# Splitting the look-ahead matmuls that run during the last row norms: three banks by token halves, the fourth at full width

A Trainium2 kernel in Tile, reviewed for correctness before it was run.

## The reference

~~~python
import jax, jax.numpy as jnp
from jax import lax
import numpy as np
D_MODEL = 1024
BATCH = 1
SEQ = 512
DEPTH = 1
D_MIX = D_MODEL
D_HGRN = D_MIX // 2
N_HGRN_HEADS = 4
HGRN_HEAD_DIM = D_HGRN // N_HGRN_HEADS
D_CONV = D_MIX - D_HGRN
N_CONV_GROUPS = 8
CONV_WIDTH = 31
D_FF = 2816
CHUNK = 64
ALPHA = (2.0 * DEPTH) ** 0.25
BETA = (8.0 * DEPTH) ** -0.25
LN_EPS = 1e-5
RMS_EPS = 1e-6
D_IN = 4 * D_HGRN + 2 * D_CONV
kernel_name = 'hgrn2_conformer_conv_hybrid_deepnorm'
def layer_norm(x, g, b):
    xf = x.astype(jnp.float32)
    mu = jnp.mean(xf, axis=-1, keepdims=True)
    var = jnp.mean(jnp.square(xf - mu), axis=-1, keepdims=True)
    y = (xf - mu) * lax.rsqrt(var + LN_EPS) * g.astype(jnp.float32) + b.astype(jnp.float32)
    return y.astype(x.dtype)
def swiglu(x, w_gate, w_up, w_down):
    return (jax.nn.silu(x @ w_gate) * (x @ w_up)) @ w_down
def hgrn2_chunkwise(q, k, v, log_f):
    B, T, H, dk = q.shape
    dv = v.shape[-1]
    n = T // CHUNK
    def to_chunks(a):
        a = a.astype(jnp.float32)
        return a.reshape(B, n, CHUNK, H, a.shape[-1]).transpose(1, 0, 3, 2, 4)
    qc, kc, vc, gc = to_chunks(q), to_chunks(k), to_chunks(v), to_chunks(log_f)
    causal = jnp.tril(jnp.ones((CHUNK, CHUNK), dtype=bool))[:, :, None]
    def step(S, inp):
        qi, ki, vi, gi = inp
        b = jnp.cumsum(gi, axis=-2)
        diff = b[..., :, None, :] - b[..., None, :, :]
        decay = jnp.exp(jnp.where(causal, diff, -jnp.inf))
        scores = jnp.einsum('bhtk,bhsk,bhtsk->bhts', qi, ki, decay)
        o_intra = jnp.einsum('bhts,bhsv->bhtv', scores, vi)
        o_inter = jnp.einsum('bhtk,bhkv->bhtv', qi * jnp.exp(b), S)
        b_last = b[..., -1:, :]
        S_new = S * jnp.exp(b_last[..., 0, :])[..., None] + jnp.einsum(
            'bhsk,bhsv->bhkv', ki * jnp.exp(b_last - b), vi)
        return S_new, o_intra + o_inter
    S0 = jnp.zeros((B, H, dk, dv), jnp.float32)
    _, o = lax.scan(step, S0, (qc, kc, vc, gc))
    return o.transpose(1, 0, 3, 2, 4).reshape(B, T, H * dv)
def setup_inputs(seed: int = 0) -> dict:
    key = jax.random.key(seed)
    ks = jax.random.split(key, 24)
    L = DEPTH
    def normal(k, shape, scale):
        return scale * jax.random.normal(k, shape, jnp.float32)
    return {
        'x': normal(ks[0], (BATCH, SEQ, D_MODEL), 1.0),
        'ffn1_w_gate': normal(ks[1], (L, D_MODEL, D_FF), D_MODEL ** -0.5),
        'ffn1_w_up': normal(ks[2], (L, D_MODEL, D_FF), D_MODEL ** -0.5),
        'ffn1_w_down': normal(ks[3], (L, D_FF, D_MODEL), BETA * D_FF ** -0.5),
        'ln1_g': 1.0 + normal(ks[4], (L, D_MODEL), 0.02),
        'ln1_b': normal(ks[5], (L, D_MODEL), 0.02),
        'w_in': normal(ks[6], (L, D_MODEL, D_IN), D_MODEL ** -0.5),
        'lb_logits': normal(ks[7], (L + 1, D_HGRN), 0.1),
        'hgrn_norm_g': 1.0 + normal(ks[8], (L, D_HGRN), 0.02),
        'conv_w': normal(ks[9], (L, CONV_WIDTH, 1, D_CONV), CONV_WIDTH ** -0.5),
        'conv_b': normal(ks[10], (L, D_CONV), 0.02),
        'conv_ln_g': 1.0 + normal(ks[11], (L, D_CONV), 0.02),
        'conv_ln_b': normal(ks[12], (L, D_CONV), 0.02),
        'w_out': normal(ks[13], (L, D_MIX, D_MODEL), BETA * D_MIX ** -0.5),
        'ln2_g': 1.0 + normal(ks[14], (L, D_MODEL), 0.02),
        'ln2_b': normal(ks[15], (L, D_MODEL), 0.02),
        'ffn2_w_gate': normal(ks[16], (L, D_MODEL, D_FF), D_MODEL ** -0.5),
        'ffn2_w_up': normal(ks[17], (L, D_MODEL, D_FF), D_MODEL ** -0.5),
        'ffn2_w_down': normal(ks[18], (L, D_FF, D_MODEL), BETA * D_FF ** -0.5),
        'ln3_g': 1.0 + normal(ks[19], (L, D_MODEL), 0.02),
        'ln3_b': normal(ks[20], (L, D_MODEL), 0.02),
    }
def reference(x, ffn1_w_gate, ffn1_w_up, ffn1_w_down, ln1_g, ln1_b, w_in, lb_logits,
              hgrn_norm_g, conv_w, conv_b, conv_ln_g, conv_ln_b, w_out, ln2_g, ln2_b,
              ffn2_w_gate, ffn2_w_up, ffn2_w_down, ln3_g, ln3_b):
    B, T, _ = x.shape
    lower_bounds = jnp.cumsum(jax.nn.softmax(lb_logits.astype(jnp.float32), axis=0), axis=0)
    for l in range(DEPTH):
        x = layer_norm(ALPHA * x + 0.5 * swiglu(x, ffn1_w_gate[l], ffn1_w_up[l], ffn1_w_down[l]),
                       ln1_g[l], ln1_b[l])
        proj = x @ w_in[l]
        q, f_raw, i_val, g_out, conv_val, conv_gate = jnp.split(
            proj, [D_HGRN, 2 * D_HGRN, 3 * D_HGRN, 4 * D_HGRN, 4 * D_HGRN + D_CONV], axis=-1)
        lb = lower_bounds[l]
        f = lb + (1.0 - lb) * jax.nn.sigmoid(f_raw.astype(jnp.float32))
        k = 1.0 - f
        log_f = jnp.log(f)
        def heads(a):
            return a.reshape(B, T, N_HGRN_HEADS, HGRN_HEAD_DIM)
        o = hgrn2_chunkwise(heads(q), heads(k), heads(i_val), heads(log_f))
        oh = o.reshape(B, T, N_HGRN_HEADS, HGRN_HEAD_DIM)
        oh = oh * lax.rsqrt(jnp.mean(jnp.square(oh), axis=-1, keepdims=True) + RMS_EPS)
        o_a = (oh.reshape(B, T, D_HGRN) * hgrn_norm_g[l].astype(jnp.float32)
               * jax.nn.sigmoid(g_out.astype(jnp.float32))).astype(x.dtype)
        u = conv_val * jax.nn.sigmoid(conv_gate)
        c = lax.conv_general_dilated(
            u, conv_w[l], window_strides=(1,), padding=[(CONV_WIDTH - 1, 0)],
            dimension_numbers=('NWC', 'WIO', 'NWC'), feature_group_count=D_CONV) + conv_b[l]
        o_b = jax.nn.silu(layer_norm(c, conv_ln_g[l], conv_ln_b[l]))
        mix = jnp.concatenate([o_a, o_b], axis=-1) @ w_out[l]
        x = layer_norm(ALPHA * x + mix, ln2_g[l], ln2_b[l])
        x = layer_norm(ALPHA * x + 0.5 * swiglu(x, ffn2_w_gate[l], ffn2_w_up[l], ffn2_w_down[l]),
                       ln3_g[l], ln3_b[l])
    return x
_first_inputs = setup_inputs
def setup_inputs(seed=0):
    import zlib
    import numpy as np
    out = dict(_first_inputs(seed))
    spreads = {}
    factors = {'ln1_g': 2.702,
     'lb_logits': 3.186,
     'hgrn_norm_g': 47.264,
     'conv_b': 6.686,
     'conv_ln_g': 38.674,
     'conv_ln_b': 38.649,
     'ln2_g': 2.838,
     'ln2_b': 2.844,
     'ln3_g': 8.046,
     'ln3_b': 8.36,
     'ln1_b': 4.415}
    for name, (base, spread) in spreads.items():
        noise = np.random.default_rng([zlib.crc32(name.encode()), seed]).standard_normal(out[name].shape)
        drawn = base * np.exp(spread * noise) if base else spread * noise
        out[name] = __import__('jax').numpy.asarray(drawn.astype(out[name].dtype))
    for name, factor in factors.items():
        out[name] = (out[name] * factor).astype(out[name].dtype)
    return out
_narrow_inputs = setup_inputs
def setup_inputs(seed=0):
    out = dict(_narrow_inputs(seed))
    wider = {'hgrn_norm_g': 4.28, 'conv_ln_g': 4.29, 'conv_ln_b': 4.29, 'ln3_g': 3.2, 'ln3_b': 3.19}
    for name, times in wider.items():
        mean = out[name].mean()
        out[name] = (mean + times * (out[name] - mean)).astype(out[name].dtype)
    return out
_drawn_inputs = setup_inputs
def setup_inputs(seed=0):
    import zlib
    import numpy as np
    out = dict(_drawn_inputs(seed))
    spreads = {}
    factors = {}
    for name, (base, spread) in spreads.items():
        noise = np.random.default_rng([zlib.crc32(name.encode()), seed]).standard_normal(out[name].shape)
        drawn = base * np.exp(spread * noise) if base else spread * noise
        out[name] = __import__('jax').numpy.asarray(drawn.astype(out[name].dtype))
    for name, factor in factors.items():
        out[name] = (out[name] * factor).astype(out[name].dtype)
    return out
~~~

## The kernel before

This version passed the check below.

Parts that the change does not touch are left out, as marked.

~~~python
from collections import deque
from itertools import chain
import concourse.bass as bass
import concourse.tile as tile
from concourse import mybir
from concourse._compat import with_exitstack
from concourse.masks import make_identity
F32 = mybir.dt.float32
BF16 = mybir.dt.bfloat16
F32R = mybir.dt.float32r
U8 = mybir.dt.uint8
AF = mybir.ActivationFunctionType
ALU = mybir.AluOpType
PSUM = bass.MemoryType.PSUM
P = 128
T = 512
D = 1024
FF = 2816
NT = T // P
NK = D // P
NF = FF // P
NP = NF // 2
PLAIN = ((0, 0), (0, 1), (1, 0))
H = T // 2
NH = 4
NC = 4
CW = 31
ALPHA = 2.0 ** 0.25
LN_EPS = 1e-5
RMS_EPS = 1e-6
MASKED = (1, 2, 4, 8)
COPIED = (16, 32, 64)
V_LB, V_CB, V_CG, V_CBB, V_CW = 0, 8, 12, 16, 20
V_N = V_CW + NC * CW
PE = mybir.EngineType.PE
SLOTS, AHEAD = 6, 4
PAIR_BANKS, FFN_ACCS = (((0, 2), (1, 3)), ((4, 6), (5, 7))), ((4, 5, 6, 7), (0, 1, 2, 3))
MM3, IDLE = 0.65, (2.6, 1.9)
IDLE_RUNS = 9
NORM_WAITS = (1.3, 6.2)
@with_exitstack
def decoder_layer(ctx, tc, x_tok, x_q, w_first, vec, bcast, ng, w_gu1, w_d1, w_i, w_g, w_col, w_o, w_gu2, w_d2, out):
    nc = tc.nc
    const = ctx.enter_context(tc.tile_pool(name="const", bufs=1))
    act = ctx.enter_context(tc.tile_pool(name="act", bufs=1))
    parts = ctx.enter_context(tc.tile_pool(name="parts", bufs=SLOTS))
    raws = ctx.enter_context(tc.tile_pool(name="raws", bufs=2))
    small = ctx.enter_context(tc.tile_pool(name="small", bufs=4))
    banks = ctx.enter_context(tc.tile_pool(name="banks", bufs=1, space=PSUM))
    def bank(i, *shape):
        return banks.tile([P, *(shape or (512,))], F32, tag=f"bank{i}", name=f"bank{i}")
    def cast(hi, raw):
        nc.scalar.copy(hi, raw)
    def rest(lo, raw, hi, engine=nc.vector):
        n = raw.shape[-1]
        step = n // 4 if engine is nc.gpsimd else n
        for j in range(0, n, step):
            sl = slice(j, j + step)
            engine.tensor_tensor(lo[..., sl], raw[..., sl], hi.bitcast(F32)[..., sl], op=ALU.subtract)
    def split(raw, hi, lo, lo_engine):
        cast(hi, raw)
        rest(lo, raw, hi, lo_engine)
    def pair_of_parts():
        return (parts.tile([P, 1024], F32R, tag="whi", name="whi"), parts.tile([P, 1024], F32R, tag="wlo", name="wlo"))
    def fetch(src, shape, lo_engine):
        raw = raws.tile([P, 1024], F32, tag="raw", name="raw")
        hi, lo = pair_of_parts()
        nc.sync.dma_start(out=raw, in_=src)
        split(raw, hi, lo, lo_engine)
        a, b = shape
        return hi.rearrange("p (a b) -> p a b", a=a), lo.rearrange("p (a b) -> p a b", a=a)
    class Quad:
        def __init__(self, src):
            self.src, self.of = src, {}
            self.raw = raws.tile([P, 4, 512], F32, tag="raw", name="raw")
        def load(self, *sl):
            nc.sync.dma_start(out=self.raw[:, slice(*sl), :], in_=self.src[:, slice(*sl), :])
        def both(self, names, value):
            hi, lo = (t.rearrange("p (a b) -> p a b", a=2) for t in pair_of_parts())
            split(value, hi, lo, nc.vector)
            self.name(names, hi, lo)
        def name(self, names, hi, lo):
            for i, n in enumerate(names):
                self.of[n] = tuple(t[:, i, :].rearrange("p (k m) -> p k m", k=4) for t in (hi, lo))
        def plain(self):
            self.both(("b11", "b12"), self.raw[:, 0:2, :])
            self.both(("b22", "b21"), self.raw[:, 2:4, :])
        def pieces(self):
            raw = self.raw.rearrange("p a (b c) -> p (a b) c", c=2 * P)
            hi, lo = zip(*(pair_of_parts() for _ in range(2)))
            hi, lo = ([t.rearrange("p (a b) -> p a b", a=2) for t in ts] for ts in (hi, lo))
            for names, h, l in zip((("b11", "b12"), ("b21", "b22")), hi, lo):
                self.name(names, h, l)
            def load(half, a, b):
                rows = slice(4 * half + a, 4 * half + b)
                nc.sync.dma_start(out=raw[:, rows, :], in_=self.src[:, rows, :])
            def step(half, a, b):
                r = raw[:, 4 * half + a:4 * half + b, :].rearrange("p k (a m) -> p a k m", a=2)
                split(r, *(t[half][:, :, a * P:b * P].rearrange("p a (k m) -> p a k m", m=P) for t in (hi, lo)),
                      nc.vector)
            return load, step
        def seven(self):
            self.both(("b11", "b21"), self.raw[:, 0:4:3, :])
            self.inner()
        def inner(self):
            raw = self.raw
            t13 = raws.tile([P, 2, 512], F32, tag="t13", name="t13", bufs=1)
            nc.vector.tensor_tensor(t13, raw[:, 1:3, :], raw[:, 0:2, :], op=ALU.subtract)
            self.both(("t1", "t3"), t13)
            hi = parts.tile([P, 1, 512], F32R, tag="w2hi", name="w2hi", bufs=2)
            lo = parts.tile([P, 1, 512], F32R, tag="w2lo", name="w2lo", bufs=2)
            split(raw[:, 2:3, :], hi, lo, nc.vector)
            self.name(("b22",), hi, lo)
            nc.vector.tensor_tensor(raw[:, 1, :], raw[:, 2, :], t13[:, 0, :], op=ALU.subtract)
            nc.vector.tensor_tensor(raw[:, 0, :], raw[:, 3, :], raw[:, 1, :], op=ALU.subtract)
            self.both(("t4", "t2"), raw[:, 0:2, :])
    todo, ready = deque(), deque()
    def ahead(n):
        while todo and sum(r[0] for r in ready) < n:
            what, *args = todo.popleft()
            if what == "unit":
                ready.append([1, fetch(*args)])
            else:
                q = Quad(*args)
                q.load(0, 4)
                getattr(q, what)()
                ready.append([3 if what == "seven" else 2, q.of])
    def plan(srcs, shape, lo_engine):
        todo.extend(("unit", s, shape, lo_engine) for s in srcs)
    def plan_quads(src, first):
        todo.extend(("plain" if (f, s) in PLAIN else "seven", src[f, s]) for f in range(first, NP) for s in range(2))
    def unit_now():
        return ready.popleft()[1]
    def unit():
        ahead(1 + AHEAD)
        return unit_now()
    tok, ch = (2, 512), (NK, P)
    plan_quads(w_gu1, 1)
    plan([w_d1[h, u] for h in range(2) for u in range(NP)], tok, nc.vector)
    plan([w_col[n] for n in (8, 9, 10, 11)], ch, nc.vector)
    plan([w_col[n] for n in (0, 4, 1, 5, 12, 13, 14, 15)], ch, nc.gpsimd)
    plan([w_i[u] for u in range(4)], tok, nc.gpsimd)
    plan([w_col[n] for n in (2, 6, 3, 7)], ch, nc.gpsimd)
    plan([w_g[u] for u in range(4)], tok, nc.gpsimd)
    plan([w_o[0, u] for u in (2, 3)], tok, nc.gpsimd)
    plan([w_o[0, u] for u in (0, 1)] + [w_o[1, u] for u in (2, 3, 0, 1)], tok, nc.vector)
    plan_quads(w_gu2, 0)
    plan([w_d2[h, u] for h in range(2) for u in range(NP)], tok, nc.vector)
    def mm3(ps, lh, ll, rh, rl, first, last, **kw):
        nc.tensor.matmul(ps, lhsT=lh, rhs=rh, start=first, stop=False, **kw)
        nc.tensor.matmul(ps, lhsT=lh, rhs=rl, start=False, stop=False, **kw)
        nc.tensor.matmul(ps, lhsT=ll, rhs=rh, start=False, stop=last, **kw)
    def slot(tag, shape, dtype, name):
        return act.tile([P, *shape], dtype, tag=tag, name=name)
    xres = [act.tile([P, D], F32, name=f"xres{i}") for i in range(NT)]
    ident = const.tile([P, P], F32, name="ident")
    negh = const.tile([P, 1], F32, name="negh")
    vecs = const.tile([P, V_N], F32, name="vecs")
    lb = const.tile([P, NH], F32, name="lb")
    oml = const.tile([P, NH], F32, name="oml")
    masks = const.tile([P, len(MASKED), P], U8, name="masks")
# ... lines 162 to 166 left out
    def rstd_of(square, eps, n):
        r = small.tile([P, n], F32, tag=f"rstd{n}", name="rstd")
# ... lines 169 to 171 left out
    def plain_operand():
        return (slot("xa0", (NK, T), F32R, "xh"), slot("xa1", (NK, T), F32R, "xl"))
    class Halves:
        def __init__(self):
# ... lines 176 to 181 left out
            self.of = {n: (t[0][:, i], t[1][:, i]) for n, (t, i) in at.items()}
        def rows(self, k, kk=slice(None)):
            return [t[:, 1:3, kk] if k else t[:, 0:4:3, kk] for t in self.parts]
        def quarter(self, t, k):
# ... lines 186 to 200 left out
    def transposed(i, b):
        xh, xl = operand
        for half in range(2):
            ps = bank(b + half, 4, P)
            for j in range(4):
                k = 4 * half + j
                nc.tensor.transpose(ps[:, j, :], xres[i][:, k * P:(k + 1) * P], ident)
            h = xh[:, 4 * half:4 * half + 4, i * P:(i + 1) * P]
            l = xl[:, 4 * half:4 * half + 4, i * P:(i + 1) * P]
            nc.scalar.copy(h, ps)
            nc.vector.tensor_tensor(l, ps, h.bitcast(F32), op=ALU.subtract)
    def transposed_halves(i, b):
        x = operand[0]
        t, sl = i // 2, slice(i % 2 * P, (i % 2 + 1) * P)
        for half in range(2):
            ps = bank(b + half, 4, P)
            for j in range(4):
                k = 4 * half + j
                nc.tensor.transpose(ps[:, j, :], xres[i][:, k * P:(k + 1) * P], ident)
            h, l = (y[:, :, sl] for y in x.of[f"a{t + 1}{half + 1}"])
            nc.scalar.copy(h, ps)
            nc.vector.tensor_tensor(l, ps, h.bitcast(F32), op=ALU.subtract)
            nc.scalar.copy(x.quarter(t, half)[:, :, sl], ps)
        if i == NT - 1:
            x.sums()
    def run(steps):
        for _ in steps:
            pass
    def weave(main, fill):
        owed = 0.0
        for idle in main:
            owed += idle
            while owed > 0.0:
                t = next(fill, None)
                if t is None:
                    owed = 0.0
                    break
                owed -= t
    def rows_out(ks, per, lhs, accs, factor, late, finish, follow=(), before=lambda u: None, then=lambda: None):
        n_units = len(ks) // per
        stats = [small.tile([P, n, 6], F32, tag=f"stats{n}", name="stats") for n in [2] * (NT - 1) + [4]]
        def part(ps, u, hi, lo, i, cols=slice(0, 512), fresh=False):
            for j in range(per):
                n = per * u + j
                h, l = lhs(ks[n])
                mm3(ps, h[:, i * P:(i + 1) * P], l[:, i * P:(i + 1) * P],
                    hi[:, j, cols], lo[:, j, cols], n == 0 or fresh and j == 0, n == len(ks) - 1)
        def add(ps, i, a, b, last=True):
            z = xres[i][:, a:b]
            nc.vector.scalar_tensor_tensor(z, ps, factor, z, op0=ALU.mult, op1=ALU.add)
            n = 256 if i == NT - 1 else 512
            for c in range(a, b, n) if last else ():
                nc.vector.bn_stats(stats[i][:, c // n, :], xres[i][:, c:c + n])
        def norm(i):
            gain, bias = gb
            mv = small.tile([P, 2], F32, tag="mv", name="mv")
            nc.vector.bn_aggr(mv, stats[i])
            r = rstd_of(mv[:, 1:2], LN_EPS / ALPHA ** 2, 1)
            for c in range(2):
                s = slice(c * 512, (c + 1) * 512)
                nc.vector.scalar_tensor_tensor(xres[i][:, s], xres[i][:, s], mv[:, 0:1], gain[:, s],
                                               op0=ALU.subtract, op1=ALU.mult)
            for c in range(2):
                s = slice(c * 512, (c + 1) * 512)
                nc.vector.scalar_tensor_tensor(xres[i][:, s], xres[i][:, s], r, bias[:, s],
                                               op0=ALU.mult, op1=ALU.add)
        acc = [bank(b) for b in accs[0]]
        with tc.manual_schedule(engines={PE}):
            for u in range(n_units):
                before(u)
                hi, lo = unit()
                for i in range(NT):
                    part(acc[i], u, hi, lo, i)
        for i in range(NT):
            add(acc[i], i, 0, 512)
        acc = [bank(b) for b in accs[1]]
        for u in range(n_units - late):
            hi, lo = unit()
            for i in range(NT):
                part(acc[i], u, hi, lo, i)
        then()
        ahead(late)
        kept = [(u, *unit_now()) for u in range(n_units - late, n_units)]
        ahead(SLOTS - late)
        with tc.manual_schedule(engines={PE}):
            left = deque()
            for i in range(NT):
                for n, (u, hi, lo) in enumerate(kept if i < NT - 1 else kept[:-1]):
                    part(acc[i], u, hi, lo, i)
                    if n == 0 and i >= 2 and left:
                        left.popleft()()
                if i < NT - 1:
                    add(acc[i], i, 512, 1024)
                else:
                    part(acc[i][:, 0:256], *kept[-1], i, slice(0, 256))
                    add(acc[i][:, 256:512], i, 768, 1024, False)
                    add(acc[i][:, 0:256], i, 512, 768)
                    ps = bank(accs[1][i - 1], 256)
                    part(ps, *kept[-1], i, slice(256, 512), True)
                    ahead(SLOTS)
                    add(ps, i, 768, 1024)
                norm(i)
                left.append(finish(i))
            follow = iter(follow)
            for wait in NORM_WAITS:
                while wait > 0.0 and (t := next(follow, None)) is not None:
                    wait -= t
                left.popleft()()
            run(follow)
    def four_halved(pp, banks):
        ahead(4)
        us = [unit_now() for _ in range(4)]
        xh, xl = operand
        pp.extend(bank(b) for b in banks)
        for t in range(2):
            sl = slice(256 * t, 256 * (t + 1))
            for ps, (hi, lo) in zip(pp, us):
                for k in range(NK):
                    mm3(ps[:, sl], hi[:, k, :], lo[:, k, :], xh[:, k, sl], xl[:, k, sl], k == 0, k == NK - 1)
                    yield MM3 / 2
        ahead(AHEAD)
    SEVEN = {"p1": ("a11", "b11"), "p2": ("a12", "b21"), "p3": ("s4", "b22"), "p4": ("a22", "t4"),
             "p5": ("s1", "t1"), "p6": ("s2", "t2"), "p7": ("s3", "t3")}
    def product(ps, x, w, n, first=True):
        xn, wn = SEVEN[n]
        (xh, xl), (wh, wl) = x.of[xn], w[wn]
        for k in range(4):
            for j, (l, r) in enumerate(((wh, xh), (wh, xl), (wl, xh))):
                nc.tensor.matmul(ps, lhsT=l[:, k, :], rhs=r[:, k, :], start=first and k == 0 and j == 0,
                                 stop=k == 3 and j == 2, skip_group_check=True)
            yield MM3 / 2
    class Pair:
        def __init__(self, bb, work):
            self.a, self.b = (bank(i, 2, H) for i in bb)
            self.work = work
        def steps(self, x, w, ns):
            a, b, work = self.a, self.b, self.work
            for n in ns:
                ps = {"p1": a[:, 0], "p2": a[:, 0], "p6": a[:, 1],
                      "p7": b[:, 0], "p4": b[:, 0], "p5": b[:, 1], "p3": b[:, 1]}[n]
                yield from product(ps, x, w, n, n in ("p1", "p5", "p6", "p7"))
                if n in ("p1", "p7", "p5"):
                    nc.scalar.copy(work[:, {"p1": 0, "p7": 1, "p5": 2}[n]], ps)
                    if n == "p5":
                        nc.vector.tensor_tensor(work[:, 1], work[:, 1], work[:, 2], op=ALU.add)
                elif n == "p6":
                    nc.vector.tensor_tensor(work[:, 0], a[:, 1], work[:, 0], op=ALU.add)
                    nc.vector.tensor_tensor(work[:, 3], work[:, 0], work[:, 1], op=ALU.add)
        def sums(self):
            u = self.work[:, 0]
            twice = bass.AP(tensor=u.tensor, offset=u.offset, ap=[list(u.ap[0]), [0, 2], [1, H]])
            nc.vector.tensor_tensor(self.work[:, 1:3], self.b, twice, op=ALU.add)
    USUAL, LAST = ("p7", "p1", "p4", "p5", "p2", "p6", "p3"), ("p1", "p7", "p2", "p4", "p5", "p6", "p3")
    def work_tile():
        return small.tile([P, 4, H], F32, tag="work", name="work", bufs=2)
    def tile_parts(w, l, k):
        return (t[:, k % 4, :] for t in w[f"b{k // 4 + 1}{l + 1}"])
    def plain(banks, x, ws):
        for ps, (w, l) in zip(banks, ((w, l) for w in ws for l in range(2))):
            for k in range(NK):
                xh, xl = x.rows(k // 4, k % 4)
                mm3(ps, *tile_parts(w, l, k), xh, xl, k == 0, k == NK - 1)
                yield MM3
    def begin(begun, x, banks):
        ahead(4)
        ws = [unit_now() for _ in range(2)]
        begun.extend(bank(i, 2, H) for i in banks)
        for t in range(2):
            for ps, (w, l) in zip(begun, ((w, l) for w in ws for l in range(2))):
                for k in range(NK):
                    xh, xl = x.of[f"a{t + 1}{k // 4 + 1}"]
                    mm3(ps[:, t], *tile_parts(w, l, k), xh[:, k % 4], xl[:, k % 4], k == 0, k == NK - 1)
                    yield MM3 / 2
        ahead(AHEAD)
    def ffn(x, begun, gb_i, finish, follow=(), then=lambda: None, later=lambda: None):
        with tc.tile_pool(name="ffn", bufs=1) as fp:
            slots = ["h2", "h3", "v", "c", "h4", "h5"]
            hs = []
            def eight(i, shape, dtype, name):
                if slots[i] in ("v", "c"):
                    return slot(slots[i], shape, dtype, name)
                return fp.tile([P, *shape], dtype, tag=slots[i], name=name)
            def h_of(f):
                if f % 2 == 0:
                    hs.append(eight(f // 2, (1 if f == NP - 1 else 2, 4, H), F32, "h"))
                return hs[f // 2][:, f % 2]
            h = []
            def gate_up(s, pr):
                g = h[-1]
                pr.sums()
                if s == 0:
                    nc.scalar.activation(g[:, 0], pr.a[:, 0], AF.Silu)
                    nc.scalar.activation(g[:, 1:4], pr.work[:, 1:4], AF.Silu)
                else:
                    nc.vector.tensor_tensor(g[:, 0], pr.a[:, 0], g[:, 0], op=ALU.mult)
                    nc.vector.tensor_tensor(g[:, 1:4], g[:, 1:4], pr.work[:, 1:4], op=ALU.mult)
            def plain_gate_up(s, banks):
                g = h[-1].rearrange("p (l t) c -> p l t c", l=2)
                for l in range(2):
                    if s == 0:
                        nc.scalar.activation(g[:, l], banks[l], AF.Silu)
                    else:
                        nc.vector.tensor_tensor(g[:, l], banks[l], g[:, l], op=ALU.mult)
            with tc.manual_schedule(engines={PE}):
                h.append(h_of(0))
                for s in range(2):
                    plain_gate_up(s, begun[2 * s:2 * s + 2])
                first = True
                for f in range(1, NP):
                    h.append(h_of(f))
                    for s in range(2):
                        ahead(3)
                        w = unit_now()
                        ahead(3)
                        bb = PAIR_BANKS[f % 2][s]
                        if (f, s) in PLAIN:
                            got = [bank(i, 2, H) for i in bb]
                            run(plain(got, x, [w]))
                            plain_gate_up(s, got)
                            continue
                        pr = Pair(bb, work_tile() if s else h[f])
                        for n in USUAL if f < NP - 1 else LAST:
                            run(pr.steps(x, w, (n,)))
                            if first and n == "p1":
                                x.last_sum()
                                first = False
                        gate_up(s, pr)
            places, hp = {}, {}
            def place(f):
                if f == 0:
                    return (small.tile([P, 1024], F32R, tag="work", name="hh", bufs=2),
                            raws.tile([P, 1024], F32R, tag="t13", name="hl", bufs=1))
                if f <= 4:
                    if f % 2:
                        places[f] = slot(f"xa{f // 2}", (2, 2, 1024), F32R, "hp")
                        t = places[f][:, 0]
                    else:
                        t = places[f - 1][:, 1]
                elif f <= 6:
                    t = slot(f"xb{f - 5}", (2, 1024), F32R, "hp")
                else:
                    t = eight(f - 7, (2, 1024), F32R, "hp")
                return (t[:, 0], t[:, 1])
            def parts_of(f):
                hp[f] = place(f)
                split(h[f].rearrange("p a b -> p (a b)"), *hp[f], nc.vector)
            def before(u):
                if u == 0:
                    parts_of(0)
                if u + 1 < NP:
                    parts_of(u + 1)
                if u == 2:
                    later()
                if u + 1 == NP - 1:
                    load_gb(gb_i, fp.tile([P, 2, D], F32, tag="h4", name="gb"))
            def lhs(n):
                f, l = divmod(n, 2)
                return tuple(y[:, l * T:(l + 1) * T] for y in hp[f])
            rows_out(range(NF), 2, lhs, FFN_ACCS, 0.5 / ALPHA, 4, finish, follow, before, then)
    x1 = Halves()
    with tc.tile_pool(name="first", bufs=1) as fst:
        one = fst.tile([P, 1], F32, name="one")
        nc.vector.memset(one, 0.0)
        nc.scalar.activation(one, one, AF.Exp)
        idle = fst.tile([P, T], BF16, name="idle")
        nc.vector.memset(idle, 0.0)
        ps = bank(7)
        for _ in range(IDLE_RUNS):
            nc.tensor.matmul(ps, lhsT=idle[:, 0:P], rhs=idle, start=True, stop=True)
        pieces = [Quad(w_first[s]) for s in range(2)]
        w0 = [q.of for q in pieces]
        pieces = [q.pieces() for q in pieces]
        for half, a, b in ((0, 0, 1), (0, 1, 2), (0, 2, 3), (0, 3, 4), (1, 0, 2), (1, 2, 4)):
            raw = x1.raw[half][:, a:b]
            nc.sync.dma_start(out=raw, in_=x_q[half, :, a:b])
            for load, _ in pieces:
                load(half, a, b)
            xh, xl = x1.rows(half, slice(a, b))
            split(raw.rearrange("p k t c -> p t k c"), xh, xl, nc.vector)
            for _, step in pieces:
                step(half, a, b)
        begun = [bank(i, 2, H) for i in range(4)]
        for k in range(NK):
            xh, xl = x1.rows(k // 4, k % 4)
            for ps, (w, l) in zip(begun, ((w, l) for w in w0 for l in range(2))):
                mm3(ps, *tile_parts(w, l, k), xh, xl, k == 0, k == NK - 1)
        ahead(2)
        x1.sums()
# ... lines 489 to 493 left out
        mx = fst.tile([P, NH], F32, name="mx")
        e = fst.tile([P, 2, NH], F32, name="e")
# ... lines 496 to 503 left out
    def make_masks():
        scratch = small.tile([P, 4, H], F32, tag="work", name="mf", bufs=2).rearrange("p a b -> p (a b)")
# ... lines 506 to 530 left out
    def lazily(make, *args):
        yield from make(*args)
    conv_first = []
    def next_operand(make):
        operand[:] = make()
    ffn(x1, begun, 0, after(transposed, 4), four_halved(conv_first, (6, 7, 0, 1)),
        lambda: next_operand(plain_operand), later)
    xh, xl = operand
    with tc.tile_pool(name="mix", bufs=1) as mp:
        fq = mp.tile([P, NH, T], F32, name="fq")
        m0, m1 = (slot(f"xb{i}", (3072,), F32, f"m{i}") for i in range(2))
        qk = [m0[:, 0:2048].rearrange("p (a h t) -> p a h t", a=2, h=2), mp.tile([P, 2, 2, T], F32, name="qk1")]
# ... lines 543 to 547 left out
        ngb = parts.tile([P, 512], F32, tag="w2lo", name="ngb", bufs=2)
        diag = [parts.tile([P, NT, P], F32, tag="w2hi", name=f"diag{i}", bufs=2) for i in range(2)]
        totals = raws.tile([P, 2, 512], F32, tag="t13", name="totals", bufs=1)
        ss = mp.tile([P, NH, NT], F32, name="ss")
# ... lines 552 to 556 left out
        def next_bank():
            turn[0] ^= 1
            return bank(6 + turn[0])
        def rows(evac):
            ahead(4)
            us = [unit_now() for _ in range(4)]
            for i in range(NT):
                ps = next_bank()
                for u, (hi, lo) in enumerate(us):
                    for j in range(2):
                        k = 2 * u + j
                        mm3(ps, xh[:, k, i * P:(i + 1) * P], xl[:, k, i * P:(i + 1) * P],
                            hi[:, j, :], lo[:, j, :], k == 0, k == NK - 1)
                        yield MM3
                if i == NT - 1:
                    ahead(AHEAD)
                evac(i, ps)
        def cols(evac):
            hi, lo = unit()
            ps = next_bank()
            for k in range(NK):
                mm3(ps, hi[:, k, :], lo[:, k, :], xh[:, k, :], xl[:, k, :], k == 0, k == NK - 1)
                yield MM3
            evac(ps)
        def value(i, ps):
# ... lines 582 to 585 left out
        def forget_query(h):
            def forget(ps):
                s = small.tile([P, T], F32, tag="work", name="sg", bufs=2)
# ... lines 589 to 592 left out
            def query(ps):
                p2 = ps.rearrange("p (t two) -> p t two", two=2)
                nc.scalar.copy(qk[h // 2][:, 0, h % 2, :].rearrange("p (t two) -> p t two", two=2)[:, :, 0], p2[:, :, 0])
                if h % 2 == 0:
                    odd.append(mp.tile([P, 2, NT, 2, 64], F32, tag="odd", name="odd"))
                nc.scalar.copy(odd[-1][:, h % 2, :, 0, :], p2[:, :, 1].rearrange("p (g t) -> p g t", g=NT))
            return chain(cols(forget), cols(query))
        us, odd = {}, []
        def gate_of(n, pg):
            s = small.tile([P, T], F32, tag="work", name="sg", bufs=2)
            nc.scalar.activation(s, pg, AF.Sigmoid)
            us[n] = mp.tile([P, T + CW - 1], F32, tag=f"u{n}", name="u")
            nc.gpsimd.memset(us[n][:, 0:CW - 1], 0.0)
            return s
        def value_of(n, s, pv):
            nc.vector.tensor_tensor(us[n][:, CW - 1:], pv, s, op=ALU.mult)
        def gated(n):
            got = []
            yield from cols(lambda ps: got.append(gate_of(n, ps)))
            yield from cols(lambda ps: value_of(n, got[0], ps))
        def convolve(ns):
            accs = {n: bank(2 + n % 2) for n in ns}
            for n in ns:
                nc.scalar.activation(accs[n], us[n][:, 0:T], AF.Identity, bias=vecs[:, V_CB + n:V_CB + n + 1],
                                     scale=vecs[:, V_CW + n * CW:V_CW + n * CW + 1])
            for j in range(1, CW):
                for n in ns:
                    w = V_CW + n * CW + j
                    nc.vector.scalar_tensor_tensor(accs[n], us[n][:, j:j + T], vecs[:, w:w + 1], accs[n],
                                                   op0=ALU.mult, op1=ALU.add)
            for n in ns:
                nc.scalar.copy(c[:, n, :], accs[n])
        nbank = {0: (4, 0), 1: (5, 1)}
        def scores(hp):
# ... lines 627 to 636 left out
            def select(h, ps, n, m, k):
                r = slice(0, P - (m if m > 2 else 0))
                mask = masks[:, n:n + 1, :].broadcast_to([P, NT, P])
                nc.vector.copy_predicated(halved(diag[h], m, k)[r], halved(mask, m, k)[r],
                                          ps.rearrange("p g (b m) -> p g b m", m=m)[r])
            yield IDLE[hp]
            both = banks_of()
            for h, ps in enumerate(both):
# ... lines 645 to 663 left out
            nc.vector.tensor_tensor(q4[..., 1], w0[..., 0], t4[..., 0], op=ALU.mult)
            yield IDLE[hp]
            both = banks_of()
            for h, ps in enumerate(both):
# ... lines 668 to 676 left out
            for h, ps in enumerate(both):
                select(h, ps[:, :, 0:64], 0, 1, 1)
                select(h, ps[:, :, 64:128], 1, 2, 1)
            yield IDLE[hp]
            for n, m in enumerate(MASKED[2:] + COPIED + (128, 256), 2):
                both = banks_of()
# ... lines 683 to 709 left out
                for h, ps in enumerate(both):
# ... lines 711 to 718 left out
                    else:
                        nc.scalar.copy(off[h][:, P:5 * P], ps.rearrange("p a b -> p (a b)"))
                yield IDLE[hp]
        def values(hp):
            for h in range(2):
# ... lines 724 to 730 left out
                sq = small.tile([P, NT, P], F32, tag="work", name="sq", bufs=2)
# ... lines 732 to 746 left out
        def conv_norm():
            def forth(i):
# ... lines 749 to 751 left out
                stt = small.tile([P, 6], F32, tag="cst", name="cst")
                nc.vector.bn_stats(stt, ps.rearrange("p a b -> p (a b)"))
                mv = small.tile([P, 2], F32, tag="mv", name="mv")
                nc.vector.bn_aggr(mv, stt)
                r = rstd_of(mv[:, 1:2], LN_EPS, 1)
                cn = small.tile([P, 4, P], F32, tag="work", name="cn", bufs=2)
# ... lines 758 to 764 left out
            c0 = forth(0)
            yield
            c1 = forth(1)
            yield
            back(0, c0)
            yield
            c2 = forth(2)
            back(1, c1)
            yield
            c3 = forth(3)
            yield
            back(2, c2)
            yield
            back(3, c3)
            for n in range(NC):
# ... lines 780 to 787 left out
        with tc.manual_schedule(engines={PE}):
            fill = chain(gated(2), gated(3), rows(value))
            weave(scores(0), fill)
            run(fill)
# ... lines 792 to 796 left out
            ah = mp.tile([P, NH, T], F32R, tag="qk1", name="ah")
            al = [mp.tile([P, T + CW - 1], F32R, tag=f"u{h}", name=f"al{h}")[:, 0:T] for h in range(NH)]
            bh = mp.tile([P, NC, T], F32R, tag="fq", name="bh")
            bl = [parts.tile([P, T], F32R, tag="w2lo", name="bl0", bufs=2)]
            b12 = mp.tile([P, 2, T], F32R, tag="odd", name="bl1")
            bl += [b12[:, 0, :], b12[:, 1, :], mp.tile([P, T], F32R, name="bl3")]
            fill = rows(gate)
            norm = conv_norm()
            def both_norms():
                for n, idle in enumerate(scores(1)):
                    if n >= 3:
                        next(norm, None)
                    yield idle
            weave(both_norms(), fill)
            run(norm)
            values(1)
            run(fill)
        def gates_between(u):
            if u in (1, 2):
                norm_gate(u - 1, ((0, 1), (4, 5))[u - 1])
            elif u == 3:
                load_gb(1, gs.rearrange("p (j i) d -> p j (i d)", j=2))
        begun = []
        rows_out((4, 5, 6, 7, 0, 1, 2, 3), 2,
                 lambda k: (ah[:, k, :], al[k]) if k < NH else (bh[:, k - NH, :], bl[k - NH]),
                 ((2, 3, 6, 7), (0, 1, 4, 5)), 1.0 / ALPHA, 4, after(transposed_halves, 6),
                 lazily(lambda: begin(begun, operand[0], (2, 3, 0, 1))),
                 before=gates_between, then=lambda: next_operand(lambda: [Halves()]))
    def store(i):
# ... lines 826 to 828 left out
        return lambda: None
    ffn(operand[0], begun, 2, store)
def kernel(**inputs):
    import numpy as np
# ... lines 833 to 841 left out
    def down_pairs(w):
        return w.reshape(2, NP, P, 2, 512).transpose(3, 1, 2, 0, 4).reshape(2, NP, P, 1024)
    def rows(w):
        return w.reshape(4, 2, P, 512).transpose(0, 2, 1, 3).reshape(4, P, 1024)
    x = a["x"][0]
    w_in = a["w_in"][0]
    wq, wf, wi, wg, wv, wc = (w_in[:, 512 * i:512 * (i + 1)] for i in range(6))
    both = np.stack([wc.reshape(D, NC, P), wv.reshape(D, NC, P)], 2).reshape(D, D)
    col = np.concatenate([wf, wq, both], 1).reshape(NK, P, 16, P).transpose(2, 1, 0, 3).reshape(16, P, NK * P)
    per = lambda v: v.reshape(-1, P).T
    vec = np.concatenate(
        [per(a["lb_logits"].reshape(-1)), per(a["conv_b"]), per(a["conv_ln_g"]), per(a["conv_ln_b"]),
         a["conv_w"].reshape(CW, NC, P).transpose(2, 1, 0).reshape(P, NC * CW)], 1)
    first = np.stack([a["ffn1_w_gate"][0], a["ffn1_w_up"][0]]).reshape(2, NK, P, 2, NP, P)[:, :, :, :, 0]
    first = first.transpose(0, 2, 1, 3, 4).reshape(2, P, NK, 2 * P)
    arrays = {
        "x_tok": x.reshape(NT, P, D),
# ... lines 859 to 864 left out
        "w_d1": down_pairs(a["ffn1_w_down"][0]),
        "w_i": rows(wi),
        "w_g": rows(wg),
        "w_col": col,
        "w_o": down(a["w_out"][0], NC),
# ... lines 870 to 874 left out
    args = [nc.dram_tensor(n, v.shape, mybir.dt.from_np(v.dtype), kind="ExternalInput").ap() for n, v in arrays.items()]
    res = nc.dram_tensor("out", (T, D), F32, kind="ExternalOutput").ap()
# ... lines 877 to 881 left out
~~~

## The change

While the last two token tiles are normalised and transposed, the tensor engine already computes the next stage's first four outputs on the token half that is ready. The change keeps that halved order for three of the four banks and computes the fourth in full-width matmuls once all tokens are transposed, which halves that bank's instruction count. The first entry of `NORM_WAITS` drops slightly so that the work placed before the last transpose is exactly the first-half work of three banks.

~~~diff
--- before.py
+++ after.py
@@ -36,9 +36,9 @@
 SLOTS, AHEAD = 6, 4
 PAIR_BANKS, FFN_ACCS = (((0, 2), (1, 3)), ((4, 6), (5, 7))), ((4, 5, 6, 7), (0, 1, 2, 3))
 MM3, IDLE = 0.65, (2.6, 1.9)
 IDLE_RUNS = 9
-NORM_WAITS = (1.3, 6.2)
+NORM_WAITS = (1.2, 6.2)
 @with_exitstack
 def decoder_layer(ctx, tc, x_tok, x_q, w_first, vec, bcast, ng, w_gu1, w_d1, w_i, w_g, w_col, w_o, w_gu2, w_d2, out):
     nc = tc.nc
     const = ctx.enter_context(tc.tile_pool(name="const", bufs=1))
@@ -313,12 +313,15 @@
         xh, xl = operand
         pp.extend(bank(b) for b in banks)
         for t in range(2):
             sl = slice(256 * t, 256 * (t + 1))
-            for ps, (hi, lo) in zip(pp, us):
+            for ps, (hi, lo) in zip(pp[:3], us):
                 for k in range(NK):
                     mm3(ps[:, sl], hi[:, k, :], lo[:, k, :], xh[:, k, sl], xl[:, k, sl], k == 0, k == NK - 1)
                     yield MM3 / 2
+        for k in range(NK):
+            mm3(pp[3], *(w[:, k, :] for w in us[3]), xh[:, k, :], xl[:, k, :], k == 0, k == NK - 1)
+            yield MM3
         ahead(AHEAD)
     SEVEN = {"p1": ("a11", "b11"), "p2": ("a12", "b21"), "p3": ("s4", "b22"), "p4": ("a22", "t4"),
              "p5": ("s1", "t1"), "p6": ("s2", "t2"), "p7": ("s3", "t3")}
     def product(ps, x, w, n, first=True):
@@ -365,13 +368,16 @@
         ahead(4)
         ws = [unit_now() for _ in range(2)]
         begun.extend(bank(i, 2, H) for i in banks)
         for t in range(2):
-            for ps, (w, l) in zip(begun, ((w, l) for w in ws for l in range(2))):
+            for ps, (w, l) in zip(begun[:3], ((w, l) for w in ws for l in range(2))):
                 for k in range(NK):
                     xh, xl = x.of[f"a{t + 1}{k // 4 + 1}"]
                     mm3(ps[:, t], *tile_parts(w, l, k), xh[:, k % 4], xl[:, k % 4], k == 0, k == NK - 1)
                     yield MM3 / 2
+        for k in range(NK):
+            mm3(begun[3], *tile_parts(ws[1], 1, k), *x.rows(k // 4, k % 4), k == 0, k == NK - 1)
+            yield MM3
         ahead(AHEAD)
     def ffn(x, begun, gb_i, finish, follow=(), then=lambda: None, later=lambda: None):
         with tc.tile_pool(name="ffn", bufs=1) as fp:
             slots = ["h2", "h3", "v", "c", "h4", "h5"]
~~~

## The check

The check is the build for the chip, then a run in the instruction-level simulator with its race detector on. The run must end, and the outputs must be finite and agree with the reference within bounds. The ways it can end:

A. it passes
B. a data race: two accesses to the same memory (SBUF, PSUM or DRAM) that nothing orders, a PSUM bank conflict among them
C. a semaphore race: a wait that different increments can meet, or an increment or clear that is not ordered with a wait and can change what the wait sees
D. deadlock or hang: instructions wait on each other for ever, whether the build finds the cycle, the simulator stops, or the run times out
E. NaN or inf turns up in an output or on the way
F. wrong values: finite, but they differ from the reference by more than the check allows
G. a read of memory that was never written or still holds another tile's data, or an access out of bounds
H. the build refuses the kernel: no space, an operand or instruction that the hardware rules do not allow, or a check of the builder such as low-precision accumulation
I. the chip stops the program with an error

## The review, before the run

**Riskiest: is a second token half read before it exists?**
In `rows_out`, `finish(0)` and `finish(1)` are popped at `i == 2` and `i == 3`. `finish(2)` and `finish(3)` remain for the `NORM_WAITS` loop. Any `t == 1` matmul emitted before `finish(3)` would read columns of `xh` or `a2x` that this stage has not yet written.

The safe budget is now 3 banks × 8 k = 24 steps of `MM3 / 2` = 0.325; before it was 32.
- Wait 1.2 leaves 0.875, 0.55, 0.225, -0.1, so 4 steps.
- Wait 6.2: 19 steps use 6.175 and leave 0.025, so a 20th runs.
- The total is 24, and nothing carries over between waits.

Each `yield` follows its matmuls, so the 24th `next` stops on the last k of the third bank. `finish(3)` is popped next, and `run(follow)` emits `t == 1` and the full-width bank afterwards. With 1.3, which equals 4 × 0.325, rounding could have allowed a fifth step and crossed the limit; 1.2 removes that doubt. This place deserves the least trust, because the margin is zero steps, but the count is exact. Both followers yield the same step. The second `ffn` passes no `follow`, so its loop only pops the `lambda: None` that `store` returned.

**Operands of the new matmuls.**
- `four_halved`: `us[3]` is `(hi, lo)` with shape `[P, NK, P]`. The starred generator supplies `lh, ll`, then `xh[:, k, :], xl[:, k, :]` supply 512 columns. `cols` already issues this form into a `[P, 512]` bank.
- `begin`: the pairs run (ws[0],0), (ws[0],1), (ws[1],0), (ws[1],1), so the fourth bank is `tile_parts(ws[1], 1, k)`, as written. `x.rows(k // 4, k % 4)` gives two `[P, 2, H]` views, hi and lo. `plain` uses them with the same `bank(i, 2, H)` output, so token order inside the bank matches what `plain_gate_up` expects.
- `zip(begun[:3], ...)` and `zip(pp[:3], us)` just stop after three.

**Values after `x.sums()`.**
The full-width `begin` matmuls read all four quarters after `transposed_halves(3)` has called `x.sums()`. The old code also emitted its fourth bank there, since about 24 of its 32 first-half steps came earlier. The plain pair `(1, 0)` reads every quarter later still, before `x.last_sum()`. Nothing is newly exposed.

**PSUM accumulation.**
As the Trainium skill's PSUM page describes, a starting matmul clears the written-bits of its whole bank on the quadrants it writes. In the three halved banks the `t == 0` group is finished before the `t == 1` group starts. The fourth bank now has one group, `k == 0` to `k == NK - 1`, covering 512 fp32 columns, exactly one bank. The order of products per output element is unchanged.

**Bank slots.**
`four_halved` takes 6, 7, 0, 1; accumulators 0 and 1 have been consumed by `add`. `begin` takes 2, 3, 0, 1, while the transposes are given base 6 and the split last tile reuses bank 4. Bank 1 is first written after `finish(3)`, as it essentially was before, and no other tile of that tag is requested in between. Consumers still read the same four banks.

**Weight slots and deadlock.**
`ahead(4)` and the closing `ahead(AHEAD)` stay at the same points. All reads of the old weights are emitted before the closing call asks for slots. PE order inside `manual_schedule` has no new backward dependence: the full-width bank waits only on transposes already emitted.

**Races.** No explicit semaphores were added; Tile orders the same tensors by the same accesses.

**Numerics.** The same three-product split is used, so only instruction widths differ.

A 95%, B 0.5%, C 0.5%, D 1%, E 0.5%, F 1%, G 1%, H 0.5%, I 0%
Forecast: A

## The result

The version passed the check. It also gave the right result on a Trainium2 chip.

## An earlier try

An earlier version of this change read memory that it had not written, or went out of bounds:

~~~text
RuntimeError: Attempt to read data for sbuf tensor xh_3257 (id: 329) accessed memory that's potentially conflicting with
  - hp_2643 (line 154, id: 262)
~~~

From that version to this one:

~~~diff
--- before.py
+++ after.py
@@ -31,19 +31,19 @@
 MASKED = (1, 2, 4, 8)
 COPIED = (16, 32, 64)
 V_LB, V_CB, V_CG, V_CBB, V_CW = 0, 8, 12, 16, 20
 V_N = V_CW + NC * CW
 PE = mybir.EngineType.PE
 SLOTS, AHEAD = 6, 4
 PAIR_BANKS, FFN_ACCS = (((0, 2), (1, 3)), ((4, 6), (5, 7))), ((4, 5, 6, 7), (0, 1, 2, 3))
 MM3, IDLE = 0.65, (2.6, 1.9)
 IDLE_RUNS = 9
-NORM_WAITS = (1.3, 6.2)
+NORM_WAITS = (1.2, 6.2)
 @with_exitstack
 def decoder_layer(ctx, tc, x_tok, x_q, w_first, vec, bcast, ng, w_gu1, w_d1, w_i, w_g, w_col, w_o, w_gu2, w_d2, out):
     nc = tc.nc
     const = ctx.enter_context(tc.tile_pool(name="const", bufs=1))
     act = ctx.enter_context(tc.tile_pool(name="act", bufs=1))
     parts = ctx.enter_context(tc.tile_pool(name="parts", bufs=SLOTS))
     raws = ctx.enter_context(tc.tile_pool(name="raws", bufs=2))
     small = ctx.enter_context(tc.tile_pool(name="small", bufs=4))
     banks = ctx.enter_context(tc.tile_pool(name="banks", bufs=1, space=PSUM))
~~~

## Which parts matter

Each of these was run through the same check:

- the change without its part at lines 40 to 40 (from `NORM_WAITS = (1.3, 6.2)`) of the kernel before: read memory that it had not written, or went out of bounds ("RuntimeError: Attempt to read data for sbuf tensor xh_3257 (id: 329) accessed memory that's potentially conflicting with /   - hp_2643 (line 154, id: 262)")
- the change without its part at lines 317 to 317 (from `for ps, (hi, lo) in zip(pp, us):`) of the kernel before: passed the check
- the change without its part at lines 321 to 321 (from `ahead(AHEAD)`) of the kernel before: was refused by the build ("  line 880, in kernel: with tile.TileContext(nc) as tc:")

## Why

**How the kernel stays inside what has been transposed.** In the loop over `i` in `rows_out`, `left.popleft()()` runs `finish(0)` at `i == 2` and `finish(1)` at `i == 3`. `finish(2)` and `finish(3)` remain for `for wait in NORM_WAITS:`. Every step drawn from `follow` before the second of these pops may read only tokens 0 to 255, apart from whatever `finish(2)` has added. The body of `after`, which builds `finish`, lies in lines left out.

**The limit moved from 32 steps to 24.** Before, the `t == 0` pass covered four banks, `4 * NK` = 32 steps of `MM3 / 2` = 0.325. With `zip(pp[:3], us)` and `zip(begun[:3], ...)` it covers three, 24 steps. The next step is `t == 1`, `k == 0` in the first bank, which reads `xh[:, 0, 256:512]`. Columns 384 to 511 are written only when `finish(3)` runs.

**The count with 1.2.** The first wait goes 0.875, 0.55, 0.225, -0.1, which is four steps. The second uses 19 × 0.325 = 6.175, keeps 0.025 and takes a twentieth. The total is 24, exactly the limit, and each `yield` comes after its matmuls, so nothing of the next step has been emitted.

**The slip that broke it.** 1.3 looks like four steps, but it is five. As doubles, 1.3 is exactly four times 0.325. The first two subtractions are ties that round up, so the fourth leaves 2^-53, and `while wait > 0.0` takes one more step. Five plus twenty is 25. The earlier try, which differs only in `NORM_WAITS`, stopped at a read of `xh` that conflicted with `hp`. That fits, since `slot("xa0", (NK, T), F32R, "xh")` takes the tag that `place` used for `hp`, and the unwritten columns still belonged to it. The change without its `NORM_WAITS` part is the same code as that try and gives the same message. The version before also took 25 steps, but within 32 that was harmless.

**The fourth bank.** Its new loop starts at `k == 0` and stops at `k == NK - 1`, so it is one complete group over 512 columns. Without the `zip(pp[:3], us)` part, the bank is computed in halves and then again at full width, and that passed. The restart overwrites the bank and leaves nothing added twice, which matches the flag rule on the Trainium skill's PSUM page. Without the loop inserted before `ahead(AHEAD)`, nothing in `four_halved` writes `pp[3]`, and the build refused the kernel. The printed line of that refusal does not state the reason; a bank that is never written is the likely one.

**`begin`.** The last pair in `for w in ws for l in range(2)` is `(ws[1], 1)`, which `tile_parts(ws[1], 1, k)` matches. `x.rows(k // 4, k % 4)` supplies both token halves in the order `plain` already uses. These reads come after `finish(3)` in code order.

**Not settled.** The parts in `begin` were not left out separately (not run). By the same count, 25 steps would break `begin` too, but the message names `xh`, the operand of `four_halved`, so that run does not show it, and `begin` alone with 1.3 was not run. Whether the change saves time is not shown.

## On a chip

This version also gave the right result on a Trainium2 chip, which agrees with the simulator pass. The simulator refused the one-step overrun because the bytes belonged to an earlier tile; what a chip would have returned for that read is not shown. This rests on the two results and the tool message; no timing was given.

## The review in hindsight

The forecast was right, and the step that decided it was the count of `follow` steps against `finish(3)`: four for 1.2, twenty for 6.2, and 24 safe steps in three banks. The review also put the least trust in this place and warned that with 1.3 "rounding could have allowed a fifth step and crossed the limit". Both runs that kept 1.3 failed there.

One small looseness remains. The review says of the old code that "about 24 of its 32 first-half steps came earlier". Taking the four subtractions from 1.3 in double precision leaves 2^-53, so the old count was 25 and one step of the fourth bank was already emitted before `finish(3)`. The conclusion that nothing is newly exposed still holds, because the plain pair `(1, 0)` reads every quarter after `x.sums()` in both versions. The rounding was named as a possibility and not worked out.

## What to carry to other kernels

When a change shortens the safe part of a generator that fills gaps, recount every loop that draws from it up to the point where the next data is written. A budget that is an exact multiple of the step, spent by repeated floating-point subtraction under `> 0.0`, can take one step more than the division says; here 1.3 took five steps of 0.325. An overrun that is harmless while there is slack becomes a read of unwritten bytes when the slack is gone.
